# A change to a kernel

A Trainium2 kernel in raw Bass. Each change is traced through the code before it is run; then its result is given, and at the end why.

## The inputs

From the reference program:

~~~python
D_MODEL = 1024
BATCH = 1
SEQ = 1024
DEPTH = 1
DEC_BATCH = 8
DEC_SEQ = 4
PAST_LEN = 2048
PAGE_SIZE = 128
HEAD_DIM = 64
N_ATT_HEADS = 8
ATT_DIM = N_ATT_HEADS * HEAD_DIM
CONV_DIM = D_MODEL - ATT_DIM
CONV_WIDTH = 3
MIX_IN = 3 * ATT_DIM + 3 * CONV_DIM
SPLITS = (ATT_DIM, 2 * ATT_DIM, 3 * ATT_DIM, 3 * ATT_DIM + CONV_DIM, 3 * ATT_DIM + 2 * CONV_DIM)
DILATED_PATTERNS = ((128, 1), (512, 4), (2048, 16))
ATT_WINDOW_MAX = 2048
Q_BLOCK = 128
N_BUCKETS = 32
MAX_DISTANCE = 2048
N_GROUPS = 4
EXPERTS_PER_GROUP = 8
N_EXPERTS = N_GROUPS * EXPERTS_PER_GROUP
TOP_K = 2
D_EXPERT = 256
D_PLE = 256
EPS = 1e-6
NEG = -1e30
kernel_name = "hybrid_dilated_attn_shortconv_hmoe_step"
_drawn_inputs = setup_inputs
def setup_inputs(seed: int = 0) -> dict:
    key = jax.random.key(seed)
    ks = jax.random.split(key, 26)
    f32 = jnp.float32
    w_buf = min(ATT_WINDOW_MAX, PAST_LEN)
    def nrm(k, shape, scale):
        return scale * jax.random.normal(k, shape, f32)
    def gain(k, shape):
        return 1.0 + 0.1 * jax.random.normal(k, shape, f32)
    return {
        "x_prompt": nrm(ks[0], (BATCH, SEQ, D_MODEL), 1.0),
        "x_sample": nrm(ks[1], (DEC_BATCH, DEC_SEQ, D_MODEL), 1.0),
        "cache_k": nrm(ks[2], (DEPTH, DEC_BATCH, w_buf, N_ATT_HEADS, HEAD_DIM), 1.0),
        "cache_v": nrm(ks[3], (DEPTH, DEC_BATCH, w_buf, N_ATT_HEADS, HEAD_DIM), 1.0),
        "state_conv": nrm(ks[4], (DEPTH, DEC_BATCH, CONV_WIDTH - 1, CONV_DIM), 1.0),
        "p_prompt": nrm(ks[5], (DEPTH, BATCH, SEQ, D_PLE), 1.0),
        "p_sample": nrm(ks[6], (DEPTH, DEC_BATCH, DEC_SEQ, D_PLE), 1.0),
        "rel_bias": nrm(ks[7], (N_BUCKETS, N_ATT_HEADS), 0.5),
        "g_mix": gain(ks[8], (DEPTH, D_MODEL)),
        "w_in": nrm(ks[9], (DEPTH, D_MODEL, MIX_IN), D_MODEL ** -0.5),
        "q_gain": gain(ks[10], (DEPTH, HEAD_DIM)),
        "k_gain": gain(ks[11], (DEPTH, HEAD_DIM)),
        "conv_w": nrm(ks[12], (DEPTH, CONV_WIDTH, CONV_DIM), CONV_WIDTH ** -0.5),
        "g_out_att": gain(ks[13], (DEPTH, ATT_DIM)),
        "g_out_conv": gain(ks[14], (DEPTH, CONV_DIM)),
        "w_out": nrm(ks[15], (DEPTH, D_MODEL, D_MODEL), D_MODEL ** -0.5),
        "g_ffn": gain(ks[16], (DEPTH, D_MODEL)),
        "w_router_group": nrm(ks[17], (DEPTH, D_MODEL, N_GROUPS), D_MODEL ** -0.5),
        "w_router_expert": nrm(ks[18], (DEPTH, D_MODEL, N_EXPERTS), D_MODEL ** -0.5),
        "w_gate": nrm(ks[19], (DEPTH, N_EXPERTS, D_MODEL, D_EXPERT), D_MODEL ** -0.5),
        "w_up": nrm(ks[20], (DEPTH, N_EXPERTS, D_MODEL, D_EXPERT), D_MODEL ** -0.5),
        "w_down": nrm(ks[21], (DEPTH, N_EXPERTS, D_EXPERT, D_MODEL), D_EXPERT ** -0.5),
        "g_ple": gain(ks[22], (DEPTH, D_MODEL)),
        "w_ple_gate": nrm(ks[23], (DEPTH, D_MODEL, D_MODEL), D_MODEL ** -0.5),
        "w_ple_proj": nrm(ks[24], (DEPTH, D_PLE, D_MODEL), D_PLE ** -0.5),
    }
def setup_inputs(seed=0):
    import zlib
    import numpy as np
    out = dict(_drawn_inputs(seed))
    spreads = {}
    factors = {'g_ple': 4.103}
    for name, (base, spread) in spreads.items():
        noise = np.random.default_rng([zlib.crc32(name.encode()), seed]).standard_normal(out[name].shape)
        drawn = base * np.exp(spread * noise) if base else spread * noise
        out[name] = __import__('jax').numpy.asarray(drawn.astype(out[name].dtype))
    for name, factor in factors.items():
        out[name] = (out[name] * factor).astype(out[name].dtype)
    return out
~~~

## The kernel

This version passes the check below. Parts that the changes do not touch are left out, as marked.

~~~python
import math
from contextlib import ExitStack
import numpy as np
import concourse.bass as bass
from concourse import mybir
F32 = mybir.dt.float32
I32 = mybir.dt.int32
BF16 = mybir.dt.bfloat16
ALU = mybir.AluOpType
ACT = mybir.ActivationFunctionType
AX = mybir.AxisListType
P = 128
D = 1024
SEQ = 1024
NB, NT = 8, 4
SAMP = NB * NT
PT = SEQ // P
TILES = PT + 1
TOK = SEQ + SAMP
H, DH = 8, 64
AD = H * DH
CD = D - AD
MIX = 3 * AD + 3 * CD
# ... lines 24 to 26 left out
NG = 4
# ... lines 28 to 52 left out
def constants():
# ... lines 54 to 80 left out
    c["c_mask"] = (r[:, None] % H == np.arange(AD)[None, :] // DH).astype(np.float32)
# ... lines 82 to 97 left out
T = TILES
USES = ((TILES + 1) // 2, TILES // 2)
ORDER = [u for i in range(PT // 2) for u in ((0, PT - 1 - i), (1, i), (1, PT - 1 - i), (0, i))]
def tp_uses(n):
    return sum(-(-(i + 1) // 4) for _, i in ORDER[:n])
def fixed(t):
    return Tile(t, t % 2, t // 2, P if t < PT else SAMP)
# ... lines 105 to 113 left out
def rows_of(prompt, sample, a):
    return sample if a.rows == SAMP else prompt[bass.ds(a.t * P, P), :]
# ... lines 116 to 119 left out
def _build(nc, I, O, ctx):
    sem_cache = {}
    def S(name):
        if name not in sem_cache:
            sem_cache[name] = ctx.enter_context(nc.semaphore(name))
        return sem_cache[name]
# ... lines 126 to 131 left out
    def view(region, at, *dims):
        n = int(np.prod(dims))
        v = region[:, at:at + n]
        if len(dims) == 2:
            v = v.rearrange("p (a b) -> p a b", a=dims[0])
        if len(dims) == 3:
            v = v.rearrange("p (a b c) -> p a b c", a=dims[0], b=dims[1])
        return v
    ident = sb("ident", P)
# ... lines 141 to 149 left out
    gqk = sb("gqk", 2 * DH)
# ... lines 151 to 153 left out
    qts = view(sb("qts", NG * SAMP), 0, NG, SAMP)
    kts = view(sb("kts", NG * SAMP), 0, NG, SAMP)
    R1 = sb("R1", 26880)
    R2 = sb("R2", 12880)
    R3 = sb("R3", 4224)
    R4 = sb("R4", 6144)
    xT = view(R1, 0, DC, TOK)
    wA = view(R1, 8448, DC, 3 * AD)
    wB = [R1[:, 20736 + 3072 * s:20736 + 3072 * (s + 1)].rearrange("p (a b c) -> p a b c", a=DC, b=3) for s in range(2)]
    QT = view(R2, 0, NG, SEQ)
    KT = view(R2, 4096, NG, SEQ)
    V = view(R2, 8192, TILES, H, DH + 1)
    yT = view(R3, 0, CC, TOK)
    x_in = [view(R3, 1024 * s, D) for s in range(2)]
    qk_sq = view(R3, 2048, D)
    junk = R3[:, 3072:3072 + 512].bitcast(BF16)
    bp = R1[0:H, 20736:20736 + ZLEN]
    logp = R4[0:H, 1152:1152 + ZLEN]
    hotp = R4[0:NBUCKET, 2304:2304 + ZLEN]
    hots = R4[:, 3456:3456 + SK + 2 * SAMP]
    relp = R4[0:NBUCKET, 4416:4424]
    relbd = R4[:, 4424:4424 + P]
    st_in = R4[0:16, 4552:4552 + CD]
    xTs = [view(R4, 1024 * s, DC, P) for s in range(2)]
    qk = [view(R4, 2048 + 1024 * s, D) for s in range(2)]
    c_sb = view(R4, 0, TOK)
    u_p = view(R4, 1056, SEQ + 2)
    u_s = view(R4, 2082, NB, NT + 2)
    conv = view(R4, 2130, TOK)
    y_sq = view(R4, 3186, TOK)
    y_sum = view(R4, 4242, TOK)
    new_out = R4[0:18, 5298:5298 + CD]
    KV = [view(R1, 4096 * s, 2, 4, AD) for s in range(3)] + [view(R1, 15872, 2, 4, AD)]
    ktc = view(R1, 12288, NG, SK)
    Z = [view(R1, 15872 + 1024 * s, SEQ) for s in range(4)]
    qst = [view(R1, 19968 + 1024 * s, SEQ) for s in range(2)]
    kst = [view(R1, 12288 + 1024 * s, SEQ) for s in range(2)]
    att = view(R1, 22016, TILES, AD)
    Eb = [view(R4, 1024 * s, SEQ) for s in range(2)]
    PTb = [view(R4, 2048 + 1024 * s, PT, P) for s in range(2)]
    Es = view(R4, 0, SKN)
# ... lines 195 to 203 stand in the diff
    w_rt = view(R1, 10240, DC, RG)
    x_re = [view(R1, 10528 + 1024 * s, D) for s in range(2)]
    m_st = [view(R1, 12576 + 1024 * s, D) for s in range(2)]
    mT = [view(R1, 14624 + 1024 * s, DC, P) for s in range(2)]
    at_st = [view(R1, 16672 + 512 * s, AD) for s in range(2)]
    y_st = [view(R1, 17696 + 512 * s, CC, P) for s in range(2)]
    atT = [view(R1, 18720 + 512 * s, CC, P) for s in range(2)]
    junkE = R1[:, 19744:19744 + 512].bitcast(BF16)
    h = view(R2, 0, TILES, D)
    scratch_at = [18432]
    def scratch(*dims):
        at = scratch_at[0]
        scratch_at[0] += int(np.prod(dims))
        assert scratch_at[0] <= 26624
        return view(R1, at, *dims)
    r_ms, r_h1, r_h2, r_t, r_tot, r_rank, r_a = (scratch(T, NE) for _ in range(7))
    r_cum = scratch(T + 1, NE)
    r_big = scratch(NE, NTH - 1)
    r_ov = scratch(4, NE)
    r_bb = scratch(NOV, NE)
    r_be = scratch(NOV)
    r_hg, r_hg2, r_ge = (scratch(T, GROUPS) for _ in range(3))
    r_c10 = scratch(T, NTH - 1)
    r_mg, r_ig, r_m1, r_i1, r_m2, r_i2, r_rk, r_bs, r_c, r_s, r_z, r_x, r_gw, r_e2 = (scratch(T) for _ in range(14))
    pos_i = sb("pos_i", 2 * TILES, I32)
    code = sb("code", 4 * TILES, I32)
    blk = sb("blk", NOV)
    ov_e = sb("ov_e", NOV, I32)
    small_i = sb("small_i", 4, I32)
    lg = sb("lg", TILES * RG)[:, :].rearrange("p (t c) -> p t c", t=TILES)
    SLOTS = [R4[:, 0:6144]] + [R1[:, 6144 * s:6144 * (s + 1)] for s in range(3)]
    wg = [s[:, 0:2048].rearrange("p (c f) -> p c f", c=DC) for s in SLOTS]
    wu = [s[:, 2048:4096].rearrange("p (c f) -> p c f", c=DC) for s in SLOTS]
    wd = [s[:, 4096:6144].rearrange("p (c f) -> p c f", c=2) for s in SLOTS]
    xg = [R3[0:CAP, 1024 * s:1024 * (s + 1)] for s in range(2)]
    xgT = [view(R3, 2048 + DC * CAP * s, DC, CAP) for s in range(2)]
    hT = [view(bias_s, 2 * CAP * s, 2, CAP) for s in range(2)]
    yo = [R2[0:CAP, 10240 + 1024 * s:10240 + 1024 * (s + 1)] for s in range(2)]
    sg = [view(R2, 12288 + 2 * CAP * s, 2, CAP) for s in range(2)]
    lists = sb("lists", 2 * NBLK, I32)
    idx_c = sb("idx_c", 4, I32)
    w_pg = view(R1, 18432, DC, D)
    w_pp = view(R1, 0, 2, D)
    y0 = [view(R1, 2048 + 1024 * s, D) for s in range(2)]
    y1 = [view(R1, 4096 + 1024 * s, D) for s in range(2)]
    h2 = [view(R1, 6144 + 1024 * s, D) for s in range(2)]
    hn = [view(R1, 8192 + 1024 * s, D) for s in range(2)]
    hnT = [view(R1, 10240 + 1024 * s, DC, P) for s in range(2)]
    gs = [view(R1, 12288 + 1024 * s, D) for s in range(2)]
    ot = [view(R1, 14336 + 1024 * s, D) for s in range(2)]
    p_in = [view(R1, 16384 + 256 * s, PLE) for s in range(2)]
    pT = [view(R1, 16896 + 256 * s, 2, P) for s in range(2)]
    junkH = R1[:, 17408:17408 + 512].bitcast(BF16)
# ... lines 257 to 259 left out
    nmax, den, rden = small[:, 54:56], small[:, 56:72], small[:, 72:88]
# ... lines 261 to 266 left out
    bank = [ctx.enter_context(nc.psum_tensor(f"pair{i}", [P, 1024], F32)) for i in range(4)]
    bk = [bank[i // 2][:, 512 * (i % 2):512 * (i % 2) + 512] for i in range(8)]
# ... lines 269 to 279 left out
    def _(sp):
        def const(dst, src):
            sp.dma_start(dst, src).then_inc(S("const_in"), 16)
        const(ident[:, :], I["c_ident"])
# ... lines 284 to 301 left out
        const(gqk[:, 0:DH], I["q_gain"][0:1, :].broadcast_to([P, DH]))
# ... lines 303 to 308 left out
        sp.dma_start(gqk[:, DH:2 * DH], I["k_gain"][0:1, :].broadcast_to([P, DH])).then_inc(S("relbd_in"), 16)
        load_x(fixed(1))
        for part in range(3):
            sp.dma_start(wA[:, :, AD * part:AD * part + AD],
                         w_in_r[:, :, AD * part:AD * part + AD]).then_inc(S(f"wA_in{part}"), 16)
# ... lines 314 to 320 left out
        def load_z(hd, s):
            sp.dma_start(Z[s], bass.AP(brev.tensor, ZLEN * hd, [[1, P], [1, SEQ]])).then_inc(S(f"att_in{s}"), 16)
        for s in range(4):
            load_z(s, s)
        for pair in range(2):
            sp.wait_ge(S("scored"), 16 * (pair + 1))
            for s in (2 * pair, 2 * pair + 1):
# ... lines 328 to 331 left out
        const(mask, I["c_mask"])
        const(sel, I["c_sel"])
        for g in range(2):
            for kind in range(2):
                for bb in range(4):
# ... lines 337 to 348 left out
                    sp.dma_start(KV[bb][0:FAR, 1, :, :].rearrange("p a d -> p (a d)"),
                                 src[0:16 * FAR, :].rearrange("(p a) d -> p (a d)", a=16)[:, 0:NT * AD]).then_inc(S(f"att_in{bb}"), 16)
# ... lines 351 to 383 left out
        with sp.If(over > 0):
            for s in range(4):
                load_expert(sp.value_load(ov_e[0:1, s:s + 1], min_val=0, max_val=NE - 1), s)
            with sp.Fori(1, NOV // 4) as i:
                for s in range(4):
                    sp.wait_ge(S("y_full"), 2 * NE + 8 * i + 2 * s - 6)
                    load_expert(sp.value_load(ov_e[0:1, bass.ds(4 * i + s, 1)], min_val=0, max_val=NE - 1), s)
# ... lines 391 to 397 left out
        def load_h(a):
# ... lines 399 to 401 left out
            lo = y_dram[SEQ:TOK, :] if a.rows == SAMP else y_dram[bass.ds(a.t * P, P), :]
            hi = y_dram[TOK + SEQ:2 * TOK, :] if a.rows == SAMP else y_dram[TOK:2 * TOK, :][bass.ds(a.t * P, P), :]
# ... lines 404 to 410 left out
    def _(pool):
        pool.memset(relbd, 0.0).then_inc(S("relbd_zero"), 1)
        pool.memset(eps, EPS).then_inc(S("ones_set"), 1)
        pool.memset(V[:, :, :, DH:DH + 1], 1.0).then_inc(S("ones_set"), 1)
# ... lines 415 to 420 left out
        def xt_copy(a):
            pool.wait_ge(S("xT_done"), 2 * a.t + 2)
            pool.tensor_copy(xT[:, :, bass.ds(a.t * P, a.rows)], xTs[a.u][:, :, 0:a.rows]).then_inc(S("xT_kept"), 1)
        def store_kv(a):
# ... lines 425 to 427 left out
            pool.dma_start(kd, qk[a.u][0:a.rows, AD:2 * AD]).then_inc(S(f"out{a.u}"), 16)
            pool.wait_ge(S("prj_free"), 3 * a.t + 3)
            pool.dma_start(vd.rearrange("r (h d) -> r h d", h=H), V[0:a.rows, a.t, :, 0:DH]).then_inc(S("v_out"), 16)
# ... lines 431 to 445 left out
        def copies(a):
# ... lines 447 to 449 left out
            pool.tensor_copy(at_st[a.u][0:a.rows, :], att[0:a.rows, a.t, :]).then_inc(S("at_copied"), 1)
            pool.tensor_tensor(y_st[a.u][:, :, 0:a.rows], yT[:, :, bass.ds(a.t * P, a.rows)],
                               gconv[:, :].unsqueeze(2).broadcast_to([P, CC, a.rows]), ALU.mult).then_inc(S("y_copied"), 1)
        def store_m(a):
            pool.wait_ge(S("m_done"), a.t + 1)
            pool.dma_start(m_dram[SEQ:TOK, :] if a.rows == SAMP else m_dram[bass.ds(a.t * P, P), :],
# ... lines 456 to 467 left out
        for k in range(2):
            pool.wait_ge(S("pos_done"), k + 1)
            for t in range(TILES):
                n = P if t < PT else SAMP
                pool.indirect_dma_start(out=list_dram, out_offset=bass.IndirectOffsetOnAxis(ap=pos_i[0:n, TILES * k + t:TILES * k + t + 1], axis=0),
# ... lines 473 to 480 left out
        def gather(n, u):
            if not (isinstance(n, int) and n < 2):
                pool.wait_ge(S("rowsT_full"), 2 * n - 2)
            pool.tensor_copy(idx_c[0:CAP, u:u + 1], lists[0:CAP, bass.ds(2 * n, 1)]).then_inc(S("src_idx"), 1)
            pool.wait_ge(S("src_idx"), n + 1)
            waits_end(pool, S("pool_seen"))
            pool.indirect_dma_start(out=xg[u], out_offset=None, in_=m_dram,
                                    in_offset=bass.IndirectOffsetOnAxis(ap=idx_c[0:CAP, u:u + 1], axis=0),
                                    bounds_check=TOK - 1, oob_is_err=False).then_inc(S(f"rows_in{u}"), 16)
        def scatter(n, u, k):
            if not (isinstance(n, int) and n < 2):
                pool.wait_ge(S(f"rows_out{u}"), 16 * k)
            pool.tensor_copy(idx_c[0:CAP, 2 + u:3 + u], lists[0:CAP, bass.ds(2 * n + 1, 1)]).then_inc(S("dst_idx"), 1)
# ... lines 494 to 496 left out
            pool.indirect_dma_start(out=y_dram, out_offset=bass.IndirectOffsetOnAxis(ap=idx_c[0:CAP, 2 + u:3 + u], axis=0),
# ... lines 498 to 527 left out
    def _(act):
# ... lines 529 to 543 left out
        def evac_qkv(a):
# ... lines 545 to 549 left out
            act.activation(qk[a.u][0:n, 0:AD], bk[4][0:n, :], ACT.Copy).then_inc(S("prj_free"), 1)
            act.wait_ge(S("prj_full"), 3 * a.t + 2)
            act.activation(qk[a.u][0:n, AD:2 * AD], bk[5][0:n, :], ACT.Copy).then_inc(S("prj_free"), 1)
            act.wait_ge(S("prj_full"), 3 * a.t + 3)
            act.activation(V[0:n, a.t, :, 0:DH], bk[6][0:n, :].rearrange("p (h d) -> p h d", h=H), ACT.Copy).then_inc(S("prj_free"), 1)
# ... lines 555 to 559 left out
            root(hd_r[0:n, :], hd_s[0:n, :], DH).then_inc(S("mean"), 1)
        def evac_qkT(a):
            n = a.rows
            act.wait_ge(S("qkT_full"), 2 * a.t + 1)
            dq = qts[:, :, :] if n == SAMP else QT[:, :, bass.ds(a.t * P, P)]
            dk = kts[:, :, :] if n == SAMP else KT[:, :, bass.ds(a.t * P, P)]
            src = bk[2].rearrange("p (g n) -> p g n", g=NG)
            if n == P:
                src = src[:, :, ::-1]
            act.activation(dq, src[:, :, 0:n], ACT.Copy).then_inc(S("qkT_free"), 1)
            act.wait_ge(S("qkT_full"), 2 * a.t + 2)
            act.activation(dk, bk[3].rearrange("p (g n) -> p g n", g=NG)[:, :, 0:n], ACT.Copy).then_inc(S("qkT_done"), 1)
        square_x(fixed(0))
        scale_x(fixed(0))
        def step(prev, cur, nxt):
            if nxt is not None:
                square_x(nxt)
                scale_x(nxt)
            evac_qkv(cur)
            if prev is not None:
                evac_qkT(prev)
        over_tiles(act, step)
        evac_qkT(fixed(8))
        for q in range(CC):
            for j, (lo, n) in enumerate(((0, 512), (512, 512), (SEQ, SAMP))):
                act.wait_ge(S("cC_full"), 3 * q + j + 1)
                if q >= 1 and j == 0:
                    act.wait_ge(S("u_done"), 3 * q)
                if q == 0 and j == 0:
                    act.wait_ge(S("xT_kept"), TILES)
                    act.wait_ge(S("prj_full"), 3 * TILES)
                act.activation(c_sb[:, lo:lo + n], bk[(3 * q + j) % 2][:, 0:n], ACT.Copy).then_inc(S("cC_done"), 1)
            act.wait_ge(S("y_done"), 3 * (q + 1))
            if q >= 1:
                act.wait_ge(S("y_sum"), q)
            act.activation(y_sq, yT[:, q, :], ACT.Square).then_inc(S("y_sq"), 1)
        act.wait_ge(S("ssc"), 3)
        root(rc, ssc, CD).then_inc(S("ssc"), 1)
        with act.Fori(0, 2) as it:
            for pp in range(2):
                def exp(n):
                    hh, i = ORDER[n]
                    act.wait_ge(S("scored"), 32 * it + 16 * pp + n + 1)
                    w = P * (i + 1)
                    act.activation(Eb[n % 2][:, 0:w], Eb[n % 2][:, 0:w], ACT.Exp, bias=nmax[:, n % 2:n % 2 + 1],
                                   scale=-1.0).then_inc(S("exp_done"), 1)
# ... lines 606 to 612 stand in the diff
                        act.activation(PTb[n % 2][:, j0:j0 + m, :],
                                       bk[4 + t_use[0] % 2].rearrange("p (a b) -> p a b", b=P)[:, 0:m, ::-1],
                                       ACT.Copy).then_inc(S("tp_free"), 1)
                        t_use[0] += 1
                exp(0)
                exp(1)
                for n in range(16):
                    evac_pt(n)
                    if n + 2 < 16:
                        exp(n + 2)
        with act.Fori(0, 2) as g:
            for bb in range(4):
                for gg in range(NG):
                    act.wait_ge(S("kn_full"), 16 * g + 4 * bb + gg + 1)
                    if gg == 0:
                        act.wait_ge(S("ss_done"), 4 * g + bb)
                    act.activation(ktc[:, gg, 0:NEAR], bk[2 + gg % 2], ACT.Copy).then_inc(S("kn_free"), 1)
            act.wait_ge(S("ss_scored"), g + 1)
            act.activation(Es, Es, ACT.Exp, bias=nms, scale=-1.0, accum_out=dens).then_inc(S("ss_exp"), 1)
            act.wait_ge(S("st_full"), 3 * g + 1)
            act.activation(PTs[:, 0:4, :].rearrange("p a b -> p (a b)"), bk[2], ACT.Copy).then_inc(S("st_done"), 1)
            act.wait_ge(S("st_full"), 3 * g + 2)
            act.activation(PTs[0:FAR, 4:8, :].rearrange("p a b -> p (a b)"), bk[3][0:FAR, :], ACT.Copy).then_inc(S("st_done"), 1)
            act.wait_ge(S("st_full"), 3 * g + 3)
            act.activation(PTs[0:SAMP, 8, :], bk[4][0:SAMP, 0:P], ACT.Copy).then_inc(S("st_done"), 1)
        def square_att(a):
            act.wait_ge(S("at_copied"), a.t + 1)
            if not a.first:
                act.wait_ge(S("ra_done"), a.t)
            act.activation(junkE[0:a.rows, 0:AD], at_st[a.u][0:a.rows, :], ACT.Square,
                           accum_out=ssa[0:a.rows, a.u:a.u + 1]).then_inc(S("ss"), 1)
            act.wait_ge(S("ss"), a.t + T + 1)
            root(msa[0:a.rows, a.u:a.u + 1], ssa[0:a.rows, a.u:a.u + 1], AD).then_inc(S("ms"), 1)
        def square_h(a):
            act.wait_ge(S("h_done"), 2 * a.t + 2)
            act.activation(junkE[0:a.rows, :], h[0:a.rows, a.t, :], ACT.Square,
                           accum_out=ssh[0:a.rows, a.u:a.u + 1]).then_inc(S("ssh"), 1)
            act.wait_ge(S("ssh"), a.t + 1)
            root(msh[0:a.rows, a.u:a.u + 1], ssh[0:a.rows, a.u:a.u + 1], D).then_inc(S("mean"), 1)
        def evac_mT(a):
            n = a.rows
# ... lines 654 to 722 left out
    def _(dve):
# ... lines 724 to 736 left out
        dve.tensor_scalar(gqk[:, 0:DH], gqk[:, 0:DH], DH ** -0.5, None, ALU.mult).then_inc(S("gq_done"), 1)
        def rstd(a):
            n, u = a.rows, a.u
            dve.wait_ge(S("ms"), a.t + 1)
            dve.reciprocal(rs_x[0:n, u:u + 1], ms_x[0:n, u:u + 1]).then_inc(S("rs_done"), 1)
# ... lines 742 to 752 left out
        def qk_norm(a):
            n, u = a.rows, a.u
            dve.wait_ge(S("qk_sq"), a.t + 1)
            dve.tensor_reduce(hd_s[0:n, :], qk_sq[0:n, :].rearrange("p (h d) -> p h d", d=DH), AX.X, ALU.add).then_inc(S("hd_sum"), 1)
            dve.wait_ge(S("mean"), a.t + 1)
            dve.reciprocal(hd_q[0:n, :], hd_r[0:n, :]).then_inc(S("rstd"), 1)
            dve.wait_ge(S("rstd"), a.t + 1)
            v = qk[u][0:n, :].rearrange("p (h d) -> p h d", d=DH)
            dve.tensor_tensor(v, v, hd_q[0:n, :].unsqueeze(2).broadcast_to([n, 2 * H, DH]), ALU.mult).then_inc(S("scaled"), 1)
            dve.wait_ge(S("scaled"), a.t + 1)
            w = qk[u][0:n, :].rearrange("p (s h d) -> p s h d", s=2, d=DH)
            dve.tensor_tensor(w, w, gqk[0:n, :].rearrange("p (s d) -> p s d", s=2).unsqueeze(2).broadcast_to([n, 2, H, DH]),
# ... lines 765 to 786 left out
                dve.wait_ge(S("cC_done"), 3 * q + j + 1)
                src = bk[2 + (3 * q + j) % 2]
                if j < 2:
                    dve.tensor_tensor(u_p[:, 2 + lo:2 + lo + n], src, c_sb[:, lo:lo + n], ALU.mult).then_inc(S("u_done"), 1)
                else:
                    dve.tensor_tensor(u_s[:, :, 2:NT + 2], src[:, 0:SAMP].rearrange("p (b t) -> p b t", t=NT),
                                      c_sb[:, SEQ:TOK].rearrange("p (b t) -> p b t", t=NT), ALU.mult).then_inc(S("u_done"), 1)
            dve.wait_ge(S("u_done"), 3 * q + 3)
            dve.wait_ge(S("us_pad"), q + 1)
            dve.tensor_copy(u_new[:, 18 * q:18 * q + 2], u_p[:, SEQ:SEQ + 2]).then_inc(S("unew"), 1)
            dve.tensor_copy(u_new[:, 18 * q + 2:18 * q + 18].rearrange("p (b j) -> p b j", j=2),
                            u_s[:, :, NT:NT + 2]).then_inc(S("unew"), 1)
            cs = conv[:, SEQ:TOK].rearrange("p (b t) -> p b t", t=NT)
            for j in range(3):
                w = wj[:, j, q:q + 1]
                if j == 0:
                    dve.tensor_scalar(conv[:, 0:SEQ], u_p[:, 0:SEQ], w, None, ALU.mult).then_inc(S("conv"), 1)
                    dve.tensor_scalar(cs, u_s[:, :, 0:NT], w, None, ALU.mult).then_inc(S("conv"), 1)
                else:
                    dve.wait_ge(S("conv"), 6 * q + 2 * j)
                    dve.scalar_tensor_tensor(conv[:, 0:SEQ], u_p[:, j:j + SEQ], w, conv[:, 0:SEQ], ALU.mult, ALU.add).then_inc(S("conv"), 1)
                    dve.scalar_tensor_tensor(cs, u_s[:, :, j:j + NT], w, cs, ALU.mult, ALU.add).then_inc(S("conv"), 1)
            dve.wait_ge(S("conv"), 6 * q + 6)
            if q == 0:
                dve.wait_ge(S("hd_sum"), TILES)
            for j, (lo, n) in enumerate(((0, 512), (512, 512), (SEQ, SAMP))):
                dve.wait_ge(S("cB_full"), 3 * q + j + 1)
                dve.tensor_tensor(yT[:, q, lo:lo + n], bk[4 + j][:, 0:n], conv[:, lo:lo + n], ALU.mult).then_inc(S("y_done"), 1)
            dve.wait_ge(S("y_sq"), q + 1)
            if q == 0:
                dve.tensor_copy(y_sum, y_sq).then_inc(S("y_sum"), 1)
            else:
                dve.wait_ge(S("y_sum"), q)
                dve.tensor_tensor(y_sum, y_sum, y_sq, ALU.add).then_inc(S("y_sum"), 1)
        dve.wait_ge(S("new_full"), 1)
        dve.tensor_copy(new_out, bk[0][0:18, :]).then_inc(S("new_done"), 1)
        dve.wait_ge(S("ssc_full"), 1)
        dve.memset(ssc, 1.0).then_inc(S("ssc"), 1)
        dve.wait_ge(S("ssc"), 1)
        dve.tensor_copy(ssc[:, 0:PT], bk[7][:, 0:PT]).then_inc(S("ssc"), 1)
        dve.tensor_copy(ssc[0:SAMP, PT:TILES], bk[7][0:SAMP, PT:TILES]).then_inc(S("ssc"), 1)
# ... lines 828 to 838 stand in the diff
                    if n < 2:
                        dve.wait_ge(S(f"att_in{2 * pp + hh}"), 16 * (it + 1))
                    dve.wait_ge(S("s_full"), base + n + 1)
                    dve.wait_ge(S("tp_full"), 24 * (2 * it + pp) + (tp_uses(n - 1) if n >= 2 else 0))
# ... lines 843 to 854 stand in the diff
                for n in range(16):
# ... lines 856 to 862 stand in the diff
        dve.memset(att[0:SAMP, PT, :], 0.0).then_inc(S("qbd_zero"), 1)
        dve.wait_ge(S("qbd_zero"), 2)
        dve.wait_ge(S("const_in"), 16 * (NCONST + 2))
        with dve.Fori(0, 2) as g:
            dve.wait_ge(S("ss_done"), 4 * g)
            for hd in range(H):
                gg, lo = hd // 2, 64 * (hd % 2)
                dve.tensor_copy(qbd[lo:lo + 64, :, gg, :, hd],
                                qts[lo:lo + 64, gg, bass.ds(16 * g, 16)].rearrange("p (b t) -> p b t", t=NT)).then_inc(S("qbd"), 1)
            dve.tensor_copy(sel_st, sel[:, g, :]).then_inc(S("qbd"), 1)
            dve.tensor_copy(bias_s[:, SK:SKN], bias_new[:, bass.ds(SAMP * g, SAMP)]).then_inc(S("qbd"), 1)
            for bb in range(4):
                for gg in range(NG):
                    dve.wait_ge(S("kf_full"), 16 * g + 4 * bb + gg + 1)
                    if gg == 0:
                        dve.wait_ge(S("ss_done"), 4 * g + bb)
                    dve.tensor_copy(ktc[:, gg, NEAR:SK], bk[4 + gg % 2][:, 0:NT * FAR]).then_inc(S("kf_free"), 1)
            dve.wait_ge(S("ss_done"), 4 * g + 4)
            dve.wait_ge(S("qbd"), 10 * g + 10)
            waits_end(dve, S("dve_seen"))
            dve.tensor_tensor_reduce(Es, bank[0][:, 0:SKN], bias_s[:, :], -1.0, 3e38, ALU.add, ALU.min, nms).then_inc(S("ss_scored"), 1)
            dve.wait_ge(S("ss_exp"), g + 1)
            dve.reciprocal(rdens, dens).then_inc(S("rdens"), 1)
            dve.wait_ge(S("rdens"), g + 1)
            dve.wait_ge(S("so_full"), 4 * g + 4)
            dve.scalar_tensor_tensor(masked, bk[6], rdens, mask, ALU.mult, ALU.mult).then_inc(S("masked"), 1)
            dve.wait_ge(S("sum_full"), g + 1)
            dve.tensor_tensor(att[0:SAMP, PT, :], bk[7][0:SAMP, :], att[0:SAMP, PT, :], ALU.add).then_inc(S("sample_done"), 1)
            dve.wait_ge(S("sample_done"), g + 1)
        def ra_of(a):
            n, u = a.rows, a.u
            dve.wait_ge(S("ms"), a.t + T + 1)
            dve.reciprocal(ra[0:n, u:u + 1], msa[0:n, u:u + 1]).then_inc(S("ra_done"), 1)
        def evac_atT(a):
            n = a.rows
            dve.wait_ge(S("atT_full"), a.t + 1)
            dve.tensor_tensor(atT[a.u][:, :, 0:n], bk[4].rearrange("p (g n) -> p g n", g=CC)[:, :, 0:n],
                              gatt[:, :].unsqueeze(2).broadcast_to([P, CC, n]), ALU.mult).then_inc(S("atT_done"), 1)
        def residual(a):
            n, u = a.rows, a.u
            dve.wait_ge(S(f"in{u}"), 16 * (a.k + 1 + USES[u]))
# ... lines 904 to 909 left out
            for j in range(2):
# ... lines 911 to 913 left out
                dve.scalar_tensor_tensor(h[0:n, a.t, c], bk[2 + j][0:n, :], rc[0:n, bass.ds(a.t, 1)], x_re[u][0:n, c],
                                         ALU.mult, ALU.add).then_inc(S("h_done"), 1)
        def make_m(a):
            n, u = a.rows, a.u
            dve.wait_ge(S("mean"), a.t + T + 1)
            dve.reciprocal(rsh[0:n, u:u + 1], msh[0:n, u:u + 1]).then_inc(S("rstd"), 1)
# ... lines 920 to 956 left out
        def first_max(val, width, mx, hot, idx):
            then(dve.tensor_reduce(mx, val, AX.X, ALU.max))
            then(dve.tensor_tensor(hot, val, bc(mx, width), ALU.is_equal))
            it = iota[:, 0:width].unsqueeze(1).broadcast_to([P, T, width])
            then(dve.tensor_scalar(hot, hot, -100.0, 100.0, ALU.mult, ALU.add))
            then(dve.tensor_tensor(hot, hot, it, ALU.add))
            then(dve.tensor_reduce(idx, hot, AX.X, ALU.min))
            then(dve.tensor_tensor(hot, it, bc(idx, width), ALU.is_equal))
# ... lines 965 to 978 left out
        for hot in (r_h1, r_h2):
            then(dve.tensor_scalar(hot[:, PT, :], hot[:, PT, :], misc[:, 63:64], None, ALU.mult))
# ... lines 981 to 1030 left out
        then(dve.reciprocal(w12[:, 0, :], r_gw))
# ... lines 1032 to 1059 left out
        def combine(a):
# ... lines 1061 to 1064 left out
            dve.scalar_tensor_tensor(h2[u][0:n, :], y0[u][0:n, :], w12[0:n, 0, bass.ds(a.t, 1)], h[0:n, a.t, :],
                                     ALU.mult, ALU.add).then_inc(S("scaled"), 1)
            dve.wait_ge(S("scaled"), a.t + T + 1)
            dve.scalar_tensor_tensor(h2[u][0:n, :], y1[u][0:n, :], w12[0:n, 1, bass.ds(a.t, 1)], h2[u][0:n, :],
                                     ALU.mult, ALU.add).then_inc(S("h2_done"), 1)
            dve.wait_ge(S("ms"), a.t + 2 * T + 1)
            dve.reciprocal(rsf[0:n, u:u + 1], msf[0:n, u:u + 1]).then_inc(S("rstd"), 1)
# ... lines 1072 to 1093 left out
    def _(pe):
        mm = pe.matmul
        pe.wait_ge(S("const_in"), 16 * NCONST)
        pe.wait_ge(S("relbd_in"), 16 * 5)
        for j in range(3):
            mm(bk[4 + j][0:H, 0:384], relp, hotp[:, 384 * j:384 * j + 384], start=True, stop=True).then_inc(S("bias_full"), 1)
        mm(bk[2], relbd, hots[:, 0:512], start=True, stop=True).then_inc(S("bias_full"), 1)
        mm(bk[3][:, 0:SK + 2 * SAMP - 512], relbd, hots[:, 512:SK + 2 * SAMP], start=True, stop=True).then_inc(S("bias_full"), 1)
        for q in range(CC):
            last = pe.transpose(bk[7][:, 16 * q:16 * q + 16], st_in[:, P * q:P * q + P], ident[0:16, 0:16])
        last.then_inc(S("bias_full"), 1)
        def trans_x(a):
# ... lines 1106 to 1109 left out
            for j in range(2):
                for c in range(4 * j, 4 * j + 4):
                    last = pe.transpose(bk[j][:, P * (c % 4):P * (c % 4) + n], x_in[a.u][0:n, c:D:DC], ident[0:n, 0:n])
                last.then_inc(S("xT_full"), 1)
        def project(a, part):
# ... lines 1115 to 1117 left out
            for s in (part,):
# ... lines 1119 to 1122 left out
                for c in range(DC):
                    last = mm(bk[4 + s][0:n, :], xTs[a.u][:, c, 0:n], wA[:, c, AD * s:AD * s + AD],
                              start=(c == 0), stop=(c == DC - 1))
                last.then_inc(S("prj_full"), 1)
        def trans_qk(a):
# ... lines 1128 to 1131 left out
            for g in range(NG):
                last = pe.transpose(bk[2][:, P * g:P * g + n], qk[a.u][0:n, P * g:P * g + P], ident[0:n, 0:n])
# ... lines 1134 to 1136 left out
            for g in range(NG):
                last = pe.transpose(bk[3][:, P * g:P * g + n], qk[a.u][0:n, AD + P * g:AD + P * g + P], ident[0:n, 0:n])
# ... lines 1139 to 1148 left out
                trans_qk(prev)
        over_tiles(pe, step)
        trans_qk(fixed(8))
        pe.wait_ge(S("ones_set"), 3)
        pe.wait_ge(S("xT_kept"), TILES)
        pe.wait_ge(S("xT_done"), 2 * TILES)
        pe.wait_ge(S("qkT_done"), TILES)
        pe.wait_ge(S("prj_free"), 3 * TILES)
        for q in range(CC):
            pe.wait_ge(S(f"wB_in{q % 2}"), 16 * (q // 2 + 1))
            for j, (lo, n) in enumerate(((0, 512), (512, 512), (SEQ, SAMP))):
                use = 3 * q + j
                for which, full, b in ((2, "cC_full", use % 2), (0, "ch_full", 2 + use % 2), (1, "cB_full", 4 + j)):
                    if which == 2 and use >= 2:
                        pe.wait_ge(S("cC_done"), use - 1)
                    if which == 0 and use >= 2:
                        pe.wait_ge(S("u_done"), use - 1)
                    if which == 1 and q >= 1:
                        pe.wait_ge(S("y_done"), 3 * (q - 1) + j + 1)
                    for c in range(DC):
                        last = mm(bk[b][:, 0:n], wB[q % 2][:, c, which, :], xT[:, c, lo:lo + n], start=(c == 0), stop=(c == DC - 1))
                    last.then_inc(S(full), 1)
        pe.wait_ge(S("unew"), 2 * CC)
        pe.wait_ge(S("cC_done"), 3 * CC)
        for q in range(CC):
            last = pe.transpose(bk[0][0:18, P * q:P * q + P], u_new[:, 18 * q:18 * q + 18], ident[:, :])
        last.then_inc(S("new_full"), 1)
        pe.wait_ge(S("y_sum"), CC)
        for t in range(TILES):
            n = P if t < PT else SAMP
            last = mm(bk[7][0:n, t:t + 1], y_sum[:, P * t:P * t + n], ones[:, 0:1], start=True, stop=True)
        last.then_inc(S("ssc_full"), 1)
        pe.wait_ge(S("new_done"), 1)
        pe.wait_ge(S("ssc"), 3)
        pe.wait_ge(S("u_done"), 3 * CC)
        pe.wait_ge(S("y_done"), 3 * CC)
        with pe.Fori(0, 2) as it:
            for pp in range(2):
                base = 32 * it + 16 * pp
                t_use = [0]
                def score(n):
# ... lines 1190 to 1196 stand in the diff
                        last = mm(bank[n % 2][:, c0:c0 + m], qst[pp][lo:lo + 64, P * i:P * i + P],
                                  kst[pp][lo:lo + 64, c0:c0 + m], start=True, stop=True)
                    last.then_inc(S("s_full"), 1)
                def trans_p(n):
                    hh, i = ORDER[n]
                    pe.wait_ge(S("exp_done"), base + n + 1)
                    for j0 in range(0, i + 1, 4):
                        m = min(4, i + 1 - j0)
                        if t_use[0] >= 2:
                            pe.wait_ge(S("tp_free"), 48 * it + 24 * pp + t_use[0] - 1)
                        else:
                            pe.wait_ge(S("tp_free"), 48 * it + 24 * pp)
                        for j in range(m):
                            last = pe.transpose(bk[4 + t_use[0] % 2][:, P * j:P * j + P], Eb[n % 2][:, P * (j0 + j):P * (j0 + j) + P], ident[:, :])
                        last.then_inc(S("tp_full"), 1)
                        t_use[0] += 1
                    return t_use[0]
# ... lines 1214 to 1227 stand in the diff
                    uses = trans_p(n)
                    if n + 2 < 16:
# ... lines 1230 to 1237 stand in the diff
                pe.wait_ge(S(f"att_in{bb}"), 32 + 64 * g + 32)
                for gg in range(NG):
                    pe.wait_ge(S("kn_free"), 16 * g + 4 * bb + gg - 1) if (4 * bb + gg) >= 2 else pe.wait_ge(S("st_done"), 3 * g)
                    for r in range(4):
                        last = pe.transpose(bk[2 + gg % 2][:, P * r:P * r + P], KV[bb][:, 0, r, P * gg:P * gg + P], ident[:, :])
                    last.then_inc(S("kn_full"), 1)
                    if 4 * bb + gg >= 2:
                        pe.wait_ge(S("kf_free"), 16 * g + 4 * bb + gg - 1)
                    for r in range(NT):
                        last = pe.transpose(bk[4 + gg % 2][:, FAR * r:FAR * r + FAR], KV[bb][0:FAR, 1, r, P * gg:P * gg + P], ident[0:FAR, 0:FAR])
                    last.then_inc(S("kf_full"), 1)
                pe.wait_ge(S("kn_free"), 16 * g + 4 * bb + 4)
                pe.wait_ge(S("kf_free"), 16 * g + 4 * bb + 4)
                pe.wait_ge(S("qbd"), 10 * g + 10)
                pe.wait_ge(S("ss_scored"), g)
                rows = slice(32 * bb, 32 * bb + 32)
                for gg in range(NG):
                    mm(bk[0][rows, :], qbd[:, bb, gg, :, :].rearrange("p t h -> p (t h)"), ktc[:, gg, 0:NEAR],
                       start=(gg == 0), stop=(gg == NG - 1))
                for gg in range(NG):
                    last = mm(bk[1][rows, 0:SK - NEAR], qbd[:, bb, gg, :, :].rearrange("p t h -> p (t h)"), ktc[:, gg, NEAR:SK],
                              start=(gg == 0), stop=(gg == NG - 1))
                for gg in range(NG):
                    last = mm(bk[1][rows, SK - NEAR:SKN - NEAR], qbd[:, bb, gg, :, :].rearrange("p t h -> p (t h)"), kts[:, gg, :],
                              start=(gg == 0), stop=(gg == NG - 1))
                last.then_inc(S("ss_done"), 1)
            pe.wait_ge(S("ss_exp"), g + 1)
            for r in range(4):
                last = pe.transpose(bk[2][:, P * r:P * r + P], Es[:, P * r:P * r + P], ident[:, :])
            last.then_inc(S("st_full"), 1)
            for r in range(4):
                last = pe.transpose(bk[3][0:FAR, P * r:P * r + P], Es[:, NEAR + FAR * r:NEAR + FAR * r + FAR], ident[:, :])
            last.then_inc(S("st_full"), 1)
            pe.transpose(bk[4][0:SAMP, 0:P], Es[:, SK:SKN], ident[:, :]).then_inc(S("st_full"), 1)
            pe.wait_ge(S("st_done"), 3 * g + 3)
            pe.wait_ge(S("masked"), g)
            for bb in range(4):
                pe.wait_ge(S(f"att_in{bb}"), 32 + 64 * g + 64)
                rows = slice(32 * bb, 32 * bb + 32)
                for r in range(4):
                    mm(bk[6][rows, :], PTs[:, r, rows], KV[bb][:, 0, r, :], start=(r == 0), stop=False)
                for r in range(NT):
                    mm(bk[6][rows, :], PTs[0:FAR, 4 + r, rows], KV[bb][0:FAR, 1, r, :], start=False, stop=False)
                last = mm(bk[6][rows, :].rearrange("p (h d) -> p h d", h=H), PTs[0:SAMP, 8, rows], V[0:SAMP, PT, :, 0:DH], start=False, stop=True)
# ... lines 1282 to 1284 left out
            mm(bk[7][0:SAMP, :], sel_st, masked, start=True, stop=True).then_inc(S("sum_full"), 1)
        def trans_att(a):
# ... lines 1287 to 1290 left out
            for q in range(CC):
                last = pe.transpose(bk[4][:, P * q:P * q + n], at_st[a.u][0:n, P * q:P * q + P], ident[0:n, 0:n])
            last.then_inc(S("atT_full"), 1)
        def out_att(a):
            n = a.rows
            pe.wait_ge(S("atT_done"), a.t + 1)
            for j in range(2):
                if not a.first:
                    pe.wait_ge(S("hA_done"), 2 * a.t + j - 1)
                for q in range(CC):
                    last = mm(bk[j][0:n, :], atT[a.u][:, q, 0:n], w_out[:, q, 512 * j:512 * j + 512], start=(q == 0), stop=(q == CC - 1))
                last.then_inc(S("oA_full"), 1)
        def out_conv(a):
            n = a.rows
            pe.wait_ge(S("y_copied"), a.t + 1)
            for j in range(2):
                if not a.first:
                    pe.wait_ge(S("h_done"), 2 * a.t + j - 1)
                for q in range(CC):
                    last = mm(bk[2 + j][0:n, :], y_st[a.u][:, q, 0:n], w_out[:, CC + q, 512 * j:512 * j + 512], start=(q == 0), stop=(q == CC - 1))
                last.then_inc(S("oC_full"), 1)
        def router(a):
            n = a.rows
            pe.wait_ge(S("m_done"), a.t + 1)
            for j in range(2):
                for c in range(4 * j, 4 * j + 4):
                    last = pe.transpose(bk[5 + j][:, P * (c % 4):P * (c % 4) + n], m_st[a.u][0:n, c:D:DC], ident[0:n, 0:n])
                last.then_inc(S("xT_full"), 1)
        def logits(a):
# ... lines 1320 to 1323 left out
            for c in range(DC):
                last = mm(bk[7][0:n, 0:RG], mT[a.u][:, c, 0:n], w_rt[:, c, :], start=(c == 0), stop=(c == DC - 1))
# ... lines 1326 to 1344 left out
        mm(bk[0][:, 0:TILES * NE], ones[:, :], av, start=True, stop=True).then_inc(S("rank_full"), 1)
        mm(bk[1][:, 0:TILES * NE], tri[:, :], av, start=True, stop=True).then_inc(S("rank_full"), 1)
        pe.wait_ge(S("routed"), 1)
        def trans_rows(n, u, k):
            pe.wait_ge(S(f"rows_in{u}"), 16 * (k + 1))
            for j in range(2):
                for c in range(4 * j, 4 * j + 4):
                    last = pe.transpose(bk[j][:, CAP * (c % 4):CAP * (c % 4) + CAP], xg[u][:, c:D:DC], ident[0:CAP, 0:CAP])
                last.then_inc(S("rowsT_full"), 1)
        def up(n, u, s, k4):
            pe.wait_ge(S("rowsT_done"), 2 * n + 2)
            pe.wait_ge(S(f"w_in{s}"), 48 * (k4 + 1))
            for w, side in ((wg[s], 0), (wu[s], 1)):
                for j in range(2):
                    for c in range(DC):
                        last = mm(bk[2 + u][:, CAP * (2 * side + j):CAP * (2 * side + j) + CAP], w[:, c, j:FE:2], xgT[u][:, c, :],
                                  start=(c == 0), stop=(c == DC - 1))
            last.then_inc(S("gu_full"), 1)
        def down(n, u, s):
            pe.wait_ge(S("hidden"), n + 1)
            for j in range(2):
                if not (isinstance(n, int) and n < 2):
                    pe.wait_ge(S("rows_done"), 2 * n - 3 + j)
                for q in range(2):
                    last = mm(bk[4 + 2 * u + j][0:CAP, :], hT[u][:, q, :], wd[s][:, q, 512 * j:512 * j + 512], start=(q == 0), stop=(q == 1))
# ... lines 1370 to 1399 left out
        def trans_h(a):
# ... lines 1401 to 1404 left out
            for q in range(2):
                last = pe.transpose(bk[6][:, P * q:P * q + n], p_in[a.u][0:n, q:PLE:2], ident[0:n, 0:n])
            last.then_inc(S("pT_full"), 1)
            pe.wait_ge(S("hn_done"), a.t + 1)
            for j in range(2):
                if not a.first:
                    pe.wait_ge(S("mT_done"), 2 * (a.t + T) + j - 1)
                for c in range(4 * j, 4 * j + 4):
                    last = pe.transpose(bk[j][:, P * (c % 4):P * (c % 4) + n], hn[a.u][0:n, c:D:DC], ident[0:n, 0:n])
                last.then_inc(S("xT_full"), 1)
        def gates(a):
            n = a.rows
            pe.wait_ge(S("pT_done"), a.t + 1)
            for j in range(2):
                if not a.first:
                    pe.wait_ge(S("ple_done"), 2 * a.t + j - 1)
                for q in range(2):
                    last = mm(bk[4 + j][0:n, :], pT[a.u][:, q, 0:n], w_pp[:, q, 512 * j:512 * j + 512], start=(q == 0), stop=(q == 1))
                last.then_inc(S("pp_full"), 1)
            pe.wait_ge(S("mT_done"), 2 * (a.t + T) + 2)
            for j in range(2):
                if not a.first:
                    pe.wait_ge(S("gate_done"), 2 * a.t + j - 1)
                for c in range(DC):
                    last = mm(bk[2 + j][0:n, :], hnT[a.u][:, c, 0:n], w_pg[:, c, 512 * j:512 * j + 512], start=(c == 0), stop=(c == DC - 1))
# ... lines 1430 to 1437 left out
OUTS = [(1, SEQ, D), (NB, NT, D), (1, 1, SEQ, H, DH), (1, 1, SEQ, H, DH), (1, 1, 2, CD),
        (1, NB, NT, H, DH), (1, NB, NT, H, DH), (1, NB, 2, CD)]
# ... lines 1440 to 1443 left out
    arrays, I = {}, {}
# ... lines 1445 to 1447 left out
        I[name] = nc.dram_tensor(f"in_{name}", a.shape, mybir.dt.from_np(a.dtype), kind="ExternalInput").ap()
# ... lines 1449 to 1456 left out
~~~

## The check

Each version is built for the chip and then run in the instruction-level simulator with its race detector on. The run must end, and the outputs must be finite and agree with the reference within bounds. A version can fail by a data race, a semaphore race, a deadlock, NaN or inf, wrong values, a read of memory that it has not written, or a refusal by the build. The simulator fills memory that was never written with NaN and refuses most reads of bytes that still belong to an earlier tile.

## Change 1, to the kernel above

~~~diff
--- before.py
+++ after.py
@@ -195,9 +195,11 @@
     PTs = view(R4, 2048, 9, P)
     qbd = R4[:, 4096:4096 + 512].rearrange("p (b g t h) -> p b g t h", b=4, g=NG, t=NT)
     masked = view(R4, 4608, AD)
-    mask = view(R4, 5120, AD)
-    sel = view(R4, 5632, 2, SAMP)
-    sel_st = view(R4, 5696, SAMP)
+    mask = view(R4, 5136, AD)
+    sel = view(R4, 5648, 2, SAMP)
+    sel_st = view(R4, 5712, SAMP)
+    vst = [view(r, at, PT, 2, DH + 1) for r, at in ((R1, 14336), (R4, 4096))]
+    OT = [R1[0:DH + 1, 15376 + P * s:15376 + P * (s + 1)] for s in range(2)]
     w_out = view(R1, 0, 2 * CC, D)
     gffn = view(R1, 8192, D)
     gple = view(R2, 9216, D)
@@ -606,7 +608,7 @@
                 t_use = [0]
                 def evac_pt(n):
                     hh, i = ORDER[n]
-                    act.wait_ge(S("o_full"), 32 * it + 16 * pp + (n - 1 if n >= 2 else 0))
+                    act.wait_ge(S("ot_full"), 32 * it + 16 * pp + (n - 1 if n >= 2 else 0))
                     for j0 in range(0, i + 1, 4):
                         m = min(4, i + 1 - j0)
                         act.wait_ge(S("tp_full"), 48 * it + 24 * pp + t_use[0] + 1)
@@ -828,11 +830,15 @@
         dve.wait_ge(S("ssc"), 4)
         dve.reciprocal(rc, rc).then_inc(S("ssc"), 1)
         dve.wait_ge(S("qkT_done"), TILES)
+        def take_pair(pair, pp):
+            dve.tensor_copy(qst[pp], QT[:, pair, :]).then_inc(S("qst"), 1)
+            dve.tensor_copy(kst[pp], KT[:, pair, :]).then_inc(S("qst"), 1)
+            dve.tensor_copy(vst[pp], V[:, 0:PT, bass.ds(2 * pair, 2), :]).then_inc(S("qst"), 1)
         with dve.Fori(0, 2) as it:
             for pp in range(2):
                 base = 32 * it + 16 * pp
-                dve.tensor_copy(qst[pp], QT[:, 2 * it + pp, :]).then_inc(S("qst"), 1)
-                dve.tensor_copy(kst[pp], KT[:, 2 * it + pp, :]).then_inc(S("qst"), 1)
+                if pp == 0:
+                    take_pair(2 * it, 0)
                 def bias(n):
                     hh, i = ORDER[n]
                     w = P * (i + 1)
@@ -843,12 +849,15 @@
                     waits_end(dve, S("dve_seen"))
                     dve.tensor_tensor_reduce(Eb[n % 2][:, 0:w], bank[n % 2][:, 0:w], Z[2 * pp + hh][:, SEQ - w:SEQ], -1.0, 3e38,
                                              ALU.add, ALU.min, nmax[:, n % 2:n % 2 + 1]).then_inc(S("scored"), 1)
+                def copy_ot(n):
+                    dve.wait_ge(S("ot_full"), base + n + 1)
+                    dve.tensor_copy(OT[n % 2], bk[6][0:DH + 1, 0:P]).then_inc(S("ot_copied"), 1)
                 def evac_o(n):
                     hh, i = ORDER[n]
                     dve.wait_ge(S("o_full"), base + n + 1)
-                    dve.reciprocal(rden[:, n:n + 1], bk[6 + n % 2][:, DH:DH + 1]).then_inc(S("rden"), 1)
+                    dve.reciprocal(rden[:, n:n + 1], bk[7][:, DH:DH + 1]).then_inc(S("rden"), 1)
                     dve.wait_ge(S("rden"), base + n + 1)
-                    dve.tensor_scalar(att[:, i, bass.ds((4 * it + 2 * pp + hh) * DH, DH)], bk[6 + n % 2][:, 0:DH],
+                    dve.tensor_scalar(att[:, i, bass.ds((4 * it + 2 * pp + hh) * DH, DH)], bk[7][:, 0:DH],
                                       rden[:, n:n + 1], None, ALU.mult).then_inc(S("o_free"), 1)
                 bias(0)
                 bias(1)
@@ -856,7 +865,13 @@
                     if n + 2 < 16:
                         bias(n + 2)
                     if n >= 1:
-                        evac_o(n - 1)
+                        copy_ot(n - 1)
+                    if n >= 2:
+                        evac_o(n - 2)
+                    if n == 8 and pp == 0:
+                        take_pair(2 * it + 1, 1)
+                copy_ot(15)
+                evac_o(14)
                 evac_o(15)
         dve.wait_ge(S("o_full"), 64)
         dve.memset(qbd, 0.0).then_inc(S("qbd_zero"), 1)
@@ -1190,7 +1205,7 @@
                     hh, i = ORDER[n]
                     lo, w = 64 * hh, P * (i + 1)
                     if n == 0:
-                        pe.wait_ge(S("qst"), 4 * it + 2 * pp + 2)
+                        pe.wait_ge(S("qst"), 6 * it + 3 * pp + 3)
                     pe.wait_ge(S("scored"), base + (n - 1 if n >= 2 else 0))
                     for c0 in range(0, w, 512):
                         m = min(512, w - c0)
@@ -1214,14 +1229,15 @@
                 def weigh(n, uses):
                     hh, i = ORDER[n]
                     pe.wait_ge(S("tp_free"), 48 * it + 24 * pp + uses)
-                    if n >= 2:
-                        pe.wait_ge(S("o_free"), base + n - 1)
-                    else:
-                        pe.wait_ge(S("o_free"), base)
+                    pe.wait_ge(S("ot_copied"), base + n)
                     for j in range(i + 1):
-                        last = mm(bk[6 + n % 2][:, 0:DH + 1], PTb[n % 2][:, j, :],
-                                  V[:, j, bass.ds(4 * it + 2 * pp + hh, 1), :].rearrange("p a d -> p (a d)"), start=(j == 0), stop=(j == i))
-                    last.then_inc(S("o_full"), 1)
+                        last = mm(bk[6][0:DH + 1, 0:P], vst[pp][:, j, hh, :], PTb[n % 2][:, j, :],
+                                  start=(j == 0), stop=(j == i))
+                    last.then_inc(S("ot_full"), 1)
+                def turn_o(n):
+                    pe.wait_ge(S("ot_copied"), base + n + 1)
+                    pe.wait_ge(S("o_free"), base + n)
+                    pe.transpose(bk[7][:, 0:DH + 1], OT[n % 2], ident[0:DH + 1, 0:DH + 1]).then_inc(S("o_full"), 1)
                 score(0)
                 score(1)
                 for n in range(16):
@@ -1230,8 +1246,12 @@
                         score(n + 2)
                     if n >= 1:
                         weigh(n - 1, last_uses)
+                    if n >= 2:
+                        turn_o(n - 2)
                     last_uses = uses
                 weigh(15, last_uses)
+                turn_o(14)
+                turn_o(15)
         pe.wait_ge(S("o_free"), 64)
         with pe.Fori(0, 2) as g:
             for bb in range(4):
~~~

### Trace

1. The hunks, in diff order.
 - R4: `mask` moves 5120→5136, `sel` 5632→5648, `sel_st` 5696→5712. New `vst[0]` is at R1 14336, `vst[1]` at R4 4096, and `OT` at R1 15376 on partitions 0:65.
 - ACT `evac_pt`: the wait on `o_full` becomes `ot_full`.
 - DVE: `take_pair` copies qst, kst and vst, at the start of pp 0 and, for pp 1, at `n == 8`.
 - DVE: new `copy_ot` (bk[6] → `OT`); `evac_o` always reads bk[7] and runs one trip later.
 - PE: the `qst` wait becomes `6 * it + 3 * pp + 3`.
 - PE: `weigh` writes `bk[6][0:DH + 1, 0:P]` and increments `ot_full`; new `turn_o` transposes into bk[7] and increments `o_full`.

2. Placement. One `vst` holds 8·2·65 = 1040 words.
 - `vst[0]` is R1 14336..15376, and `OT` is 15376..15632. `kst[1]` ends at 14336 and `Z[0]` starts at 15872, so neither is touched.
 - `vst[1]` is R4 4096..5136. PTb ends at 4096 and `mask` now starts at 5136.
 - `mask` ends at 5648, `sel` at 5712 and `sel_st` at 5744, inside 6144.
 There is no overlap among buffers of the attention loop.

3. Can an older or later tenant of those words still be active?
 - R4 4096..5136 held parts of `y_sq` and `y_sum`. The last reader of `y_sum` is PE's `mm(bk[7][0:n, t:t + 1], y_sum...`, and DVE passes `dve.wait_ge(S("ssc_full"), 1)` before the loop.
 - R1 14336..15632 held wA. PE's projections precede the same `ssc_full`.
 - `qbd` and `masked` (4096..5120) are written after `dve.wait_ge(S("o_full"), 64)`. The 64th `turn_o` needs `ot_copied` 64, hence the last `weigh`, the final reader of vst[1].
 - `ktc` (12288 up to at most 15872, judging by `KV[3]`) is written after `kn_full` or `kf_full`, which PE raises after `o_free` 64.
 - The mask DMA is issued after `scored` 32, while vst[1] is still in use, but it starts at 5136. `new_out` (5298..5810) overlapped the old mask as well as the new one. The wait for its store is in a left-out line, but the new mask takes in no word of `new_out` above 5648, a range that the old `sel` and `sel_st` already entered.

4. Who orders DVE's new read of `V[:, 0:PT, ...]` after its writers? Pool writes the ones column and ACT writes columns 0:DH. PE passes `pe.wait_ge(S("ones_set"), 3)` and `pe.wait_ge(S("prj_free"), 3 * TILES)` before the wB matmuls, and DVE waits on their `cB_full`. Both writers are therefore ordered before `take_pair`. All 128 partitions of tiles 0..7 are written. The slice [128, 8, 2, 65] matches the view; pair 2·it+1 gives heads 4·it+2 and 4·it+3, so `hh` selects head 4it+2pp+hh, as before.

5. `qst` counts. Each take adds 3. At it=0 the first take ends at 3 and the `n == 8` take at 6; at it=1 the ends are 9 and 12. PE waits for 3, 6, 9, 12, and one engine makes every increment. WAR: the take at it=0, n=8 writes slot 1, which has no reader yet. At it=1 the slot 0 take comes after DVE's `evac_o(15)` of pp 1, beyond all PE reads of slot 0. At it=1, n=8, slot 1 was last read before that same point.

6. Arithmetic of `weigh`. The Trainium skill's TensorE page gives `lhsT.T @ rhs`. lhsT = `vst[pp][:, j, hh, :]` is [128 keys, 65], and rhs = `PTb[n % 2][:, j, :]` is [128 keys, 128 queries]. The result is [65, 128], 512 bytes per partition, in one bank, with `start=(j == 0)`. ACT's `::-1` still restores the query order. `turn_o` takes [65, 128] with a 65×65 identity and gives [128, 65], the denominator in column 64, which is what `evac_o` reads. The transpose is fp32 from SBUF to PSUM, and DVE reads PSUM with one tensor input: legal.

7. PSUM hand-over. `weigh(0)` at base 0 waits `ot_copied` ≥ 0. Its earlier bk[6] readers are closed by `y_done` 3·CC. `weigh(8)` waits base+8, meaning `copy_ot(7)` has finished; `weigh(15)` waits base+15. For bk[7], the ssc readers are closed by `ssc` ≥ 3, a count that the memset and both copies are needed to reach. `turn_o(8)` waits `o_free` base+8, so `evac_o(7)` is done. PE and DVE can be active at once only in separate banks of 6 and 7, so the collision in the Trainium skill's PSUM page does not arise.

8. `OT` slots. `copy_ot(n)` overwrites what `turn_o(n-2)` read. On DVE, trip n executes `copy_ot(n-1)`, then `evac_o(n-2)`, which waits `o_full` base+n-1; `copy_ot(n)` comes in trip n+1. Trip 2 therefore finishes `evac_o(0)` before `copy_ot(2)` in trip 3. At the end, `copy_ot(15)` follows trip 15's `evac_o(13)`. The next pp starts after `evac_o(15)`. Closed. PE's read follows the `ot_copied` base+n+1 wait.

9. PTb reuse: `evac_pt(n)` waits `ot_full` base+n-1, which is `weigh(n-2)`, the last reader of slot n%2. For n<2, base covers the preceding pp. The rename follows the semaphore that `weigh` now raises.

10. Is there a cycle between PE and DVE?
 - First trips: PE 0 does trans_p(0), score(2); DVE 0 does bias(2), whose `tp_uses(1)` comes from trans_p(0). PE 1 does trans_p(1), score(3), weigh(0); DVE 1 does bias(3), copy_ot(0). PE 2 does trans_p(2), score(4), weigh(1) needing copy_ot(0), and turn_o(0); DVE 2 does bias(4), copy_ot(1), evac_o(0).
 - Trip 8: weigh(7) needs copy_ot(6) from DVE trip 7; turn_o(6) needs evac_o(5), also trip 7. DVE then does bias(10), copy_ot(7), evac_o(6), take_pair, which needs no semaphore.
 - End: weigh(15) needs copy_ot(14), trip 15; turn_o(14) needs evac_o(13), trip 15. Then copy_ot(15), evac_o(14), turn_o(15), evac_o(15) follow in turn.
 - ACT's evac_pt(n) needs weigh(n-2), PE trip n-1. PE's trans_p(n) has at most two uses and needs evacuations no later than evac_pt(n-1), hence weigh(n-3). No cycle appears.

11. Counts: `ot_full`, `ot_copied`, `o_full` and `o_free` each gain 16 per pp and reach 64, matching the unchanged 64 waits. The `rden` wait still follows the reciprocal on DVE, as the skill's VectorE warning on same-engine reads requires.

12. Forecast. The riskiest new access is `vst[1]` on R4 4096..5136, beside the early mask DMA and under the later `qbd`. The move to 5136 closes the first, and `o_full` 64 the second. The trace leads to a pass.

Verdict before the run: it passes the check (chance of passing: 91 in 100).

### Result

The version passed the check.

## Why change 1 passed

A near version failed with a data race:

~~~text
PsumBankConflict: PSUM bank conflict (core 0): DVE READ(pair3) and the earlier PE WRITE(pair3) both use PSUM bank 6, partitions 0-31, and nothing orders them: the earlier instruction is PE instruction #715 and engine DVE is only synchronized with PE instructions through #705.
Prior Instruction I-4996 :  PE Matmult out=[dt.float32@pair3_set:[[1024, 65], [1, 128]]] in=[dt.float32@R4_set+2944:[[6144, 128], [1, 128]], dt.float32@R1_set+15311:[[26880, 128], [1, 65]]] start_tensor_calc=False stop_tensor_calc=True tile_size=(128, 128) tile_position=(0, 0)  update:S[ot_full]++1
[cut]
~~~

From that version to this one:

~~~diff
--- before.py
+++ after.py
@@ -852,11 +852,11 @@
                 def copy_ot(n):
                     dve.wait_ge(S("ot_full"), base + n + 1)
-                    dve.tensor_copy(OT[n % 2], bk[6 + n % 2][0:DH + 1, 0:P]).then_inc(S("ot_copied"), 1)
+                    dve.tensor_copy(OT[n % 2], bk[6][0:DH + 1, 0:P]).then_inc(S("ot_copied"), 1)
                 def evac_o(n):
                     hh, i = ORDER[n]
                     dve.wait_ge(S("o_full"), base + n + 1)
-                    dve.reciprocal(rden[:, n:n + 1], bk[6 + n % 2][:, P + DH:P + DH + 1]).then_inc(S("rden"), 1)
+                    dve.reciprocal(rden[:, n:n + 1], bk[7][:, DH:DH + 1]).then_inc(S("rden"), 1)
                     dve.wait_ge(S("rden"), base + n + 1)
-                    dve.tensor_scalar(att[:, i, bass.ds((4 * it + 2 * pp + hh) * DH, DH)], bk[6 + n % 2][:, P:P + DH],
+                    dve.tensor_scalar(att[:, i, bass.ds((4 * it + 2 * pp + hh) * DH, DH)], bk[7][:, 0:DH],
                                       rden[:, n:n + 1], None, ALU.mult).then_inc(S("o_free"), 1)
                 bias(0)
@@ -1230,13 +1230,13 @@
                     hh, i = ORDER[n]
                     pe.wait_ge(S("tp_free"), 48 * it + 24 * pp + uses)
-                    pe.wait_ge(S("ot_copied"), base + (n - 1 if n >= 2 else 0))
+                    pe.wait_ge(S("ot_copied"), base + n)
                     for j in range(i + 1):
-                        last = mm(bk[6 + n % 2][0:DH + 1, 0:P], vst[pp][:, j, hh, :], PTb[n % 2][:, j, :],
+                        last = mm(bk[6][0:DH + 1, 0:P], vst[pp][:, j, hh, :], PTb[n % 2][:, j, :],
                                   start=(j == 0), stop=(j == i))
                     last.then_inc(S("ot_full"), 1)
                 def turn_o(n):
                     pe.wait_ge(S("ot_copied"), base + n + 1)
-                    pe.wait_ge(S("o_free"), base + (n - 1 if n >= 2 else 0))
-                    pe.transpose(bk[6 + n % 2][:, P:P + DH + 1], OT[n % 2], ident[0:DH + 1, 0:DH + 1]).then_inc(S("o_full"), 1)
+                    pe.wait_ge(S("o_free"), base + n)
+                    pe.transpose(bk[7][:, 0:DH + 1], OT[n % 2], ident[0:DH + 1, 0:DH + 1]).then_inc(S("o_full"), 1)
                 score(0)
                 score(1)
~~~

The change could most easily have broken where PE fills one PSUM bank while DVE empties it. The passing code gives each stage its own bank. `weigh` writes `bk[6][0:DH + 1, 0:P]` after `ot_copied` reaches base + n, so `copy_ot(n-1)` has finished. `turn_o` writes bk[7] after `o_free` reaches base + n, so `evac_o(n-1)` has finished.

The near version kept both results in `bk[6 + n % 2]`, in different columns. Its `weigh(n)` waited only for `copy_ot(n-2)`, and nothing held it behind `evac_o(n-2)`, which reads columns from P up in the same bank.

The message fits `weigh(2)`. The address R4+2944 is `PTb[0]`, block 7 (2048 + 896). R1+15311 is `vst[0]` at j = 7, hh = 1 (14336 + 910 + 65). ORDER[2] is (1, 7).

The DVE read is not named; it is likely in `evac_o(0)`. After `turn_o(0)`, PE issues one transpose, one score matmul and eight `weigh(2)` matmuls. Those ten match #705 to #715 if waits are not numbered.

The message states the rule: the same bank and partitions, with nothing ordering the pair. The Trainium skill's PSUM page agrees that disjoint columns of one bank × quadrant still collide. The near version was not run on a chip.

The trace in hindsight. The forecast was right. Step 7 decided it: it separates banks 6 and 7 and checks both waits, `ot_copied` base+n and `o_free` base+n, which are exactly the places where the near version differs. Step 12 instead named `vst[1]` on R4 as the riskiest access; that choice was a judgement, and the near run shows the bank hand-over breaking. Step 3 rested on a left-out line for the wait on the store of `new_out`. The pass settles, for the simulator, the doubts over that overlap, over the `vst` and `OT` placement and over a PE–DVE cycle. The chip was not run.

To carry over. When a change inserts a second PE stage between a matmul and its DVE reader, check for each PSUM bank that every PE write waits for all earlier DVE reads of that bank, including reads of other columns.
